# A change to a kernel

A Trainium2 kernel in raw Bass. Each change is traced through the code before it is run; then its result is given, and at the end why.

## The inputs

From the reference program:

~~~python
D_MODEL = 1024
BATCH = 1
SEQ = 512
DEPTH = 1
N_Q_HEADS = 16
N_KV_HEADS = 4
HEAD_DIM = 64
WINDOW = 128
ATTN_BLOCK = 128
ROPE_THETA = 500000.0
ROPE_DIM = HEAD_DIM // 4
HGRN_HEADS = 8
HGRN_DK = 128
HGRN_DV = 128
HGRN_CHUNK = 64
D_FF = 2816
ATTN_WIDTH = N_Q_HEADS * HEAD_DIM
KV_WIDTH = N_KV_HEADS * HEAD_DIM
HGRN_KWIDTH = HGRN_HEADS * HGRN_DK
HGRN_VWIDTH = HGRN_HEADS * HGRN_DV
IN_WIDTHS = (ATTN_WIDTH, KV_WIDTH, KV_WIDTH, HGRN_KWIDTH, HGRN_KWIDTH, HGRN_VWIDTH, HGRN_VWIDTH, D_MODEL, D_MODEL)
D_IN = sum(IN_WIDTHS)
DEEPNORM_ALPHA = (2 * DEPTH) ** 0.25
DEEPNORM_BETA = (8 * DEPTH) ** -0.25
LN_EPS = 1e-5
RMS_EPS = 1e-6
NEG_INF = -1e30
_first_inputs = first_inputs
_narrow_inputs = first_inputs
MIX_WIDTH = D_MODEL // 2
N_BRANCH = 4
EPS = 1e-6
RWKV_HEAD_DIM = 64
RWKV_HEADS = MIX_WIDTH // RWKV_HEAD_DIM
RWKV_DECAY_LORA = 64
RWKV_A_LORA = 64
RWKV_G_LORA = 128
RWKV_DECAY_SCALE = 0.6065306597
RWKV_GN_EPS = 64e-5
GLA_HEADS = 4
GLA_DV = MIX_WIDTH
def setup_inputs(seed=0):
    out = dict(first_inputs(seed))
    for name, value in second_inputs(seed + 1).items():
        if name != "x":
            out[name + "_2"] = value
    for name, value in third_inputs(seed + 2).items():
        if name != "x":
            out[name + "_3"] = value
    return out
def setup_inputs(seed=0):
    import zlib
    import numpy as np
    out = dict(_drawn_inputs(seed))
    spreads = {}
    factors = {'mlstm_i_bias_2': 200.0,
     'gm_ln_g_3': 25.336,
     'gm_ln_b_3': 27.659,
     'gm_b_s_3': 25.994,
     'fox_b_f_3': 46.544,
     'final_norm_g_3': 21.509,
     'ffn_norm_g_3': 3.215,
     'ffn_conv_b_3': 3.1,
     'fox_w_qkvf_3': 8.0,
     'fox_w_o_3': 8.0}
    for name, (base, spread) in spreads.items():
        noise = np.random.default_rng([zlib.crc32(name.encode()), seed]).standard_normal(out[name].shape)
        drawn = base * np.exp(spread * noise) if base else spread * noise
        out[name] = __import__('jax').numpy.asarray(drawn.astype(out[name].dtype))
    for name, factor in factors.items():
        out[name] = (out[name] * factor).astype(out[name].dtype)
    return out
~~~

## The kernel

This version passes the check below. Parts that the changes do not touch are left out, as marked.

~~~python
from contextlib import ExitStack
import math
import numpy as np
import concourse.bass as bass
from concourse import mybir
F32 = mybir.dt.float32
F32R = mybir.dt.float32r
ACT = mybir.ActivationFunctionType
ALU = mybir.AluOpType
AX_X = mybir.AxisListType.X
P = 128
S = 512
TT = S // P
D = 1024
DT = D // P
D_FF = 2816
FT = D_FF // P
# ... lines 18 to 38 left out
    for base in (0, 64):
# ... lines 40 to 53 left out
    for base in (0, 8, 64, 72):
# ... lines 55 to 82 left out
def room(nc, stack, name, shape, dtype):
    t = stack.enter_context(nc.sbuf_tensor(name, shape, dtype))
    fill = -((4 * math.prod(shape[1:]) + 31) // 32 * 32) % LINE // 4
    if fill:
        stack.enter_context(nc.sbuf_tensor(f"{name}_fill", [P, fill], dtype))
    return t
class Stage:
    def __init__(self, nc, name):
        self.nc, self.name, self.stack, self.sems = nc, name, ExitStack(), []
# ... lines 92 to 98 left out
    def sb(self, name, shape, dtype=F32):
        return room(self.nc, self.stack, f"{self.name}_{name}", shape, dtype)
    def ps(self, name, shape):
        return self.stack.enter_context(self.nc.psum_tensor(f"{self.name}_{name}", shape, F32))
    def sem(self, name):
        self.sems.append(self.stack.enter_context(self.nc.semaphore(f"{self.name}_{name}")))
        return self.sems[-1]
class InOrder:
    def __init__(self, eng, sem):
        self.eng, self.sem, self.base, self.n = eng, sem, 0, 0
# ... lines 109 to 116 left out
    def __init__(self, sem, names):
        self.sem, self.names = sem, names.split()
        assert len(set(self.names)) == len(self.names)
# ... lines 120 to 129 left out
    def __init__(self, sem, names, missing):
        self.sem, self.even = sem, names.split()
        self.odd = [n for n in self.even if n not in missing.split()]
        assert len(set(self.even)) == len(self.even)
# ... lines 134 to 148 left out
    def __init__(self, nc, table, column, ring):
        self.nc, self.table, self.column, self.ring = nc, table, column, ring
    def tab(self, name, part=P):
        at, width = TABLE_AT[name]
        return self.table[0:part, at:at + width]
    def col(self, name, i=0, n=1):
        at = COLUMN_AT[name] + i
        return self.column[:, bass.ds(at, n)]
class Pair:
    def __init__(self, make, name, shape, of=None):
        self.hi, self.lo = of or (make(f"{name}_hi", shape, F32R), make(f"{name}_lo", shape, F32R))
        self.value = self.hi.bitcast(F32) if hasattr(self.hi, "bitcast") else self.hi[:].bitcast(F32)
        self.ready = None
    def view(self):
        return Pair(None, None, None, (self.hi, self.lo))
    def comes(self, sem, base, step=1):
# ... lines 165 to 171 left out
class Ring:
    RAW, SLOTS = 2, 3
    LOADED, READY = 4, 2
    def __init__(self, nc, stack):
# ... lines 176 to 181 left out
        self.rounded, self.parted, self.used = (stack.enter_context(nc.semaphore(f"w_{n}")) for n in ("rounded", "parted", "used"))
        self.sources, self.taken, self.base, self.end = [], 0, 0, 0
# ... lines 184 to 193 left out
        self.base, self.end = self.end, self.taken
# ... lines 195 to 198 left out
        for sem in (*self.landed, self.rounded, self.parted, self.used):
# ... lines 200 to 258 left out
    def __init__(self, st, c, x, w_d, n, inbox, banks, bias=None):
        self.c, self.x, self.n, self.ring = c, x, n, c.ring
        self.inbox, self.banks, self.bias = inbox, banks, bias or {}
        self.per = len(inbox)
        self.moved = st.sem("moved")
        self.pieces = {}
    def add(self, r, m, source):
        self.pieces[r, m] = self.ring.add(source)
# ... lines 267 to 273 left out
    def tensor(self, pe, r, m, some=None):
        some = range(DT) if some is None else some
        if some[0] == 0:
            self.wait_moved(pe, (r - 1) * self.per + m - len(self.banks) + 1)
        self.ring.products(pe, self.pieces[r, m], self.banks[m % len(self.banks)], self.x, DT, some)
# ... lines 279 to 293 left out
def windowed(c, name, x, w_d, y, box, qb, kb, vb, sinks, next_inputs, following):
    nc = c.nc
    scale, pairs, units, wide = 0.125, DT, 8, 2 * P
    with Stage(nc, name) as st:
        st.sb("box_held", [P, 4, S])
        qz, kk, vz = st.sb("qz", [P, 2, 2, S]), st.sb("kk", [P, 2, S]), st.sb("vz", [P, 2, 2, TT, P])
        rq, out, prob, probT = st.sb("rq", [P, S]), st.sb("out", [P, S]), st.sb("prob", [P, 2, wide]), st.sb("probT", [P, 4, wide])
        ident_r, masks_r = st.sb("ident_r", [P, P], F32R), st.sb("masks_r", [P, 2, P], F32R)
        top, nmax, rsum, esink, rinv = (st.sb(n, [P, pairs * units]) for n in ("top", "nmax", "rsum", "esink", "rinv"))
        sc, tr, o, pj = st.ps("sc", [P, 3, S]), st.ps("tr", [P, 2, S]), st.ps("o", [P, S]), st.ps("pj", [P, 2, S])
        cleared, masked, moved, turned, cosined, spun, q_ready, k_ready, vturned, v_ready = (
            st.sem(n) for n in ("cleared", "masked", "moved", "turned", "cosined", "spun", "q_ready", "k_ready", "vturned", "v_ready"))
        scored, topped, scaled, maxed, sunk, exped, summed, inverted, normed, transposed, copied, weighed, stored, outed, parted = (
            st.sem(n) for n in ("scored", "topped", "scaled", "maxed", "sunk", "exped", "summed", "inverted", "normed", "transposed",
                                "copied", "weighed", "stored", "outed", "parted"))
# ... lines 309 to 311 left out
        bias = {"q": qb, "k": kb, "v": vb}
        tiles += [("next", m) for m in range(len(next_inputs))]
        pieces = [c.ring.add(w_d[4 + n]) for n in range(own)] + [c.ring.add(source) for source, _, _ in next_inputs]
        c.ring.follow(following)
        last = pairs * units
        halves = [slice(64 * h, 64 * h + 64) for h in range(2)]
# ... lines 318 to 327 left out
        for U in range(last):
# ... lines 329 to 352 left out
        with nc.Block() as block:
# ... lines 354 to 496 left out
            def _(dve):
# ... lines 498 to 507 left out
                def add(tile):
                    dve.wait_ge(spun, turns.index(tile) + 1)
                    kind, p = tile
                    if kind == "k":
                        dve.tensor_tensor(kk[:, p, :], box[:, home[tile], :], rq[:, :], ALU.add).then_inc(k_ready, 1)
                    else:
                        if p >= 2:
                            dve.wait_ge(scored, units * (p - 1))
                        for h in range(2):
                            dve.tensor_tensor(qz[halves[h], p % 2, h, :], box[halves[h], home[tile], :], rq[halves[h], :],
                                              ALU.add).then_inc(q_ready, 1)
                def wait_added(tile):
                    n = turns.index(tile)
                    for kind, sem in (("q", q_ready), ("k", k_ready)):
# ... lines 522 to 529 left out
                def maxima(U):
                    n = span(U)[1] * P
                    at = slice(U, U + 1)
                    dve.wait_ge(scored, U + 1)
                    dve.tensor_reduce(top[:, at], sc[:, U % 3, 0:n], AX_X, ALU.max).then_inc(topped, 1)
                    dve.wait_ge(topped, U + 1)
                    dve.tensor_scalar(top[:, at], top[:, at], scale, sinks(U // units, U % 2), ALU.mult, ALU.max).then_inc(scaled, 1)
# ... lines 537 to 553 left out
                for U in range(last):
                    if U % units == 2 and U > units:
                        split(U // units - 1)
# ... lines 557 to 560 left out
                        wait_added(extra[U])
                        spin(extra[U])
                        cosine(extra[U])
# ... lines 564 to 574 stand in the diff
        top, nmax, rsum, rinv = (st.sb(n, [P, pairs * units]) for n in ("top", "nmax", "rsum", "rinv"))
        sc, tr, o, pj = st.ps("sc", [P, 3, S]), st.ps("tr", [P, 2, S]), st.ps("o", [P, S]), st.ps("pj", [P, 2, S])
        rows_here = [st.sem(f"rows_here{q}") for q in range(2)]
        cleared, emptied, one, masked, q_ready, k_ready, v_moved, vturned, v_ready = (
            st.sem(n) for n in ("cleared", "emptied", "one", "masked", "q_ready", "k_ready", "v_moved", "vturned", "v_ready"))
        scored, topped, maxed, exped, inverted, normed, transposed, copied, weighed, stored, outed, parted = (
            st.sem(n) for n in ("scored", "topped", "maxed", "exped", "inverted", "normed", "transposed", "copied", "weighed",
                                "stored", "outed", "parted"))
        pieces = {(p, m): c.ring.add(w_d[p, :, m, :]) for p in range(1, pairs) for m in range(3)}
        c.ring.follow(following)
        last = pairs * units
        halves = [slice(64 * h, 64 * h + 64) for h in range(2)]
        ones = [slice(64 - 64 * h, 65 - 64 * h) for h in range(2)]
        def blocks(U):
# ... lines 589 to 597 left out
        def wait_slot(eng, p, n):
# ... lines 599 to 604 left out
            if p_ >= 0:
                if n_ == 0:
                    eng.wait_ge(v_ready, 2 * (p_ + 1))
                else:
                    eng.wait_ge(copied, units * p_ + n_)
        with nc.Block() as block:
            @block.sync
            def _(sp):
                def rows(p):
# ... lines 614 to 617 left out
                    else:
                        sp.wait_ge(scored, units * (p - 1))
                    for h in range(2):
                        sp.dma_start(kk[ones[h], p % 2, h, :], forget[2 * p + h:2 * p + h + 1, :]).then_inc(rows_here[p % 2], 16)
# ... lines 622 to 628 left out
            def _(pe):
                def fill(p, u):
                    for q, m, k in beside(p, u):
                        if k == 0:
                            if m == 0:
                                pe.wait_ge(k_ready, 2 * q)
                            elif m == 1 and q > 1:
                                pe.wait_ge(v_moved, q - 1)
# ... lines 637 to 639 left out
                def turn_values(p):
# ... lines 641 to 645 left out
                    done.then_inc(vturned, 1)
                def scores(U):
# ... lines 648 to 651 left out
                    if U % units == 0:
                        pe.wait_ge(rows_here[p % 2], 32 * (p // 2 + 1))
                        pe.wait_ge(q_ready, 2 * (p + 1))
                        pe.wait_ge(k_ready, 2 * (p + 1))
# ... lines 656 to 658 left out
                    pe.matmul(sc[:, U % 3, n - P:n], ident_r[:, :], mask_r[:, :], start=False, stop=True).then_inc(scored, 1)
# ... lines 660 to 677 left out
                for U in range(last):
# ... lines 679 to 683 left out
                    pe.wait_ge(normed, U + 1)
# ... lines 685 to 694 left out
            def _(pool):
                for h in range(2):
                    pool.memset(vz[:, 0, h, :, halves[1 - h]], 0.0).then_inc(emptied, 1)
                pool.wait_ge(emptied, 2)
                for h in range(2):
                    pool.memset(kk[halves[1 - h], 1, h, :], 0.0).then_inc(emptied, 1)
                    pool.memset(qz[halves[1 - h], 1, h, :], 0.0).then_inc(emptied, 1)
                pool.wait_ge(emptied, 6)
                for h in range(2):
                    pool.memset(vz[:, 1, h, :, halves[1 - h]], 0.0).then_inc(emptied, 1)
                pool.wait_ge(emptied, 8)
                c.ring.parts(pool)
# ... lines 707 to 728 stand in the diff
                        act.wait_ge(weighed, units // 2 * (p - 1))
                    turned = tr[:, slot(p, 0), :].rearrange("p (t f) -> p t f", t=TT)
                    for h in range(2):
                        act.activation(vz[:, p % 2, h, :, halves[h]], turned[:, :, halves[h]], ACT.Copy).then_inc(v_ready, 1)
                def exps(U):
                    n = blocks(U) * P
# ... lines 735 to 739 left out
                def norms(U):
                    n = blocks(U) * P
                    act.wait_ge(inverted, U + 1)
                    act.activation(prob[:, U % 2, 0:n], prob[:, U % 2, 0:n], ACT.Copy, scale=rinv[:, U:U + 1]).then_inc(normed, 1)
                def copies(U):
# ... lines 745 to 748 left out
                    act.activation(probT[:, U % 4, 0:n], tr[:, slot(U // units, U % units + 1), 0:n], ACT.Copy).then_inc(copied, 1)
                def store(p):
                    act.wait_ge(weighed, units // 2 * (p + 1))
                    if p:
                        act.wait_ge(parted, p)
                    act.activation(out[:, :], o[:, :], ACT.Copy).then_inc(stored, 1)
                for h in range(2):
                    act.activation(qz[halves[h], 0, h, :], box[halves[h], 0, :], ACT.Copy).then_inc(q_ready, 1)
# ... lines 757 to 760 left out
                for U in range(last):
                    p, u = U // units, U % units
# ... lines 763 to 765 left out
                        store(p - 1)
                    copies(U)
                    if U + 1 < last:
# ... lines 769 to 781 stand in the diff
                for tile in (kk, qz):
                    for h in range(2):
                        dve.memset(tile[halves[1 - h], 0, h, :], 0.0).then_inc(cleared, 1)
                for h in range(2):
                    dve.tensor_copy(kk[halves[h], 0, h, :], box[halves[h], 1, :]).then_inc(k_ready, 1)
                dve.tensor_copy(ident_r[:, :], c.tab("ident")).then_inc(masked, 1)
                dve.tensor_copy(mask_r[:, :], c.tab("mask_diag")).then_inc(masked, 1)
                def row_of_ones(q):
                    dve.wait_ge(*((emptied, 6) if q else (cleared, 4)))
                    for h in range(2):
                        dve.memset(qz[ones[h], q, h, :], 1.0).then_inc(one, 1)
# ... lines 793 to 797 left out
                def maxima(U):
                    n = blocks(U) * P
                    dve.wait_ge(scored, U + 1)
# ... lines 801 to 806 stand in the diff
                row_of_ones(0)
                maxima(0)
                maxima(1)
                row_of_ones(1)
                for U in range(last):
                    if U % units == 2 and U > units:
                        split(U // units - 1)
# ... lines 814 to 819 stand in the diff
def log_sigmoid_act(act, q, u, v):
    q(act.activation(u, v, ACT.Abs))
    q(act.activation(u, u, ACT.Exp, scale=-1.0))
    return act.activation(u, u, ACT.Ln, bias=1.0)
def causal_conv(dve, q, out, pad, taps, weight, bias, done=None):
# ... lines 825 to 832 left out
    def __init__(self, st, **per):
        self.per = per
        self.sems = {name: st.sem(name) for name in per}
# ... lines 836 to 840 left out
def rwkv(c, name, x, w_d, up_d, y, lora, keep, kept, spare, gate_d, part_out, pad, following):
    nc = c.nc
    with Stage(nc, name) as st:
# ... lines 844 to 851 left out
        tri, inv, part, level = spare
# ... lines 853 to 862 left out
        ring, gate_left = c.ring, st.sem("gate_left")
# ... lines 864 to 1202 left out
    def __init__(self, c, st, on_pool=False):
        self.c, self.st, self.ring, self.on_pool = c, st, c.ring, on_pool
        self.acc, self.stat = st.ps("acc", [P, self.BANKS, S]), st.ps("stat", [P, 2, S])
        self.done = st.sem("done")
        self.achain, self.dchain = st.sem("achain"), st.sem("dchain")
        self.tiles, self.bank, self.holder = 0, 0, [0] * self.BANKS
# ... lines 1209 to 1215 left out
    def __init__(self, bank, x, source, kt, k0=0, start=True, stop=True):
        self.bank, self.x, self.source, self.kt, self.k0, self.start, self.stop = bank, x, source, kt, k0, start, stop
# ... lines 1218 to 1220 left out
class Linear:
    def __init__(self, flow, name, tiles, together=1):
        self.flow, self.c, self.name, self.together = flow, flow.c, name, together
        self.first, self.n = flow.tiles, len(tiles)
        flow.tiles += len(tiles)
        self.pieces, self.banks, self.freed, self.ends = [], [], [], []
        for t, pieces in enumerate(tiles):
# ... lines 1228 to 1236 left out
    def sem(self, name):
        return self.flow.st.sem(f"{self.name}_{name}")
    def acc(self, t, bank=0):
        return self.flow.acc[:, self.banks[t][bank], :]
    def tensor(self, pe, after=None):
# ... lines 1242 to 1258 left out
    def scalar(self, act):
        for s, t, p in self.pieces:
            if s + 1 == self.ends[t]:
                self.act_epilogue(act, t)
            self.flow.ring.round(act, s + Ring.SLOTS)
    def vector(self, dve, q):
        for s, t, p in self.pieces:
            if s + 1 == self.ends[t]:
                self.dve_epilogue(dve, q, t)
            self.flow.rest(dve, s + Ring.SLOTS)
    def parity(self, t):
        return (self.first + t) % 2
    def wait_made(self, eng, t):
        eng.wait_ge(self.flow.ring.used, self.ends[t])
# ... lines 1273 to 1275 left out
    def finish(self, ins):
        ins.then_inc(self.flow.done, 1)
class SwiGLU(Linear):
    def __init__(self, flow, name, w_d, x, hidden, n, gate, together=1):
        super().__init__(flow, name, [[Piece(part, x, w_d[t, :, part, :], DT) for part in range(2)] for t in range(n)], together)
        self.hidden, self.gate, self.gated = hidden, gate, self.sem("gated")
        hidden.comes(flow.done, self.first)
# ... lines 1283 to 1293 left out
    def __init__(self, flow, name, w_d, x, hidden, n, rs, pad, gate, conv, gate_w, gate_b, val_w=None, val_b=None):
        super().__init__(flow, name, [[Piece(part, x, w_d[t, :, part, :], DT) for part in range(2)] for t in range(n)])
        self.hidden, self.rs, self.pad, self.gate, self.conv = hidden, rs, pad, gate, conv
        self.taps = [(gate_w, gate_b, gate)] + ([(val_w, val_b, conv)] if val_w else [])
        self.padded, self.tapped, self.convolved, self.gated = (self.sem(n) for n in ("padded", "tapped", "convolved", "gated"))
        hidden.comes(flow.done, self.first)
# ... lines 1300 to 1344 left out
    def __init__(self, flow, name, w_d, branch, gates, so_far, pair):
        super().__init__(flow, name, [row_pieces(0, branch, w_d[t], DT) for t in range(DT)])
        self.gates, self.so_far, self.pair = gates, so_far, pair
        pair.comes(flow.done, self.first)
# ... lines 1349 to 1351 left out
        gate, sum_ = self.gates[:, t, :], self.so_far[:, t, :]
# ... lines 1353 to 1358 left out
    def __init__(self, flow, name, w_d, src, kt, x, alpha, total, squares, sq, landed=None):
        super().__init__(flow, name, [row_pieces(0, src, w_d[t], kt) for t in range(DT)])
        self.landed = landed
        self.x, self.alpha, self.total, self.squares, self.sq = x, alpha, total, squares, sq
        self.squared, self.summed = self.sem("squared"), self.sem("summed")
# ... lines 1364 to 1382 left out
    def __init__(self, flow, name, before, x, rs, small, g, b, pair=None, sq=None):
        self.flow, self.name, self.before, self.x, self.pair, self.rs, self.small = flow, name, before, x, pair, rs, small
        self.g, self.b, self.sq = g, b, sq
        self.first = flow.tiles
# ... lines 1387 to 1389 left out
        self.stated, self.msq, self.varied, self.rooted, self.centred, self.scaled, self.normed, self.hid, self.squared, self.summed = (
            flow.st.sem(f"{name}_{n}") for n in
            ("stated", "msq", "varied", "rooted", "centred", "scaled", "normed", "hid", "squared", "summed"))
    def tensor(self, pe):
        f, before, ones = self.flow, self.before, self.flow.c.tab("ones")
# ... lines 1395 to 1450 left out
    def __init__(self, flow, name, w_d, src, kt, x, squares, sq, g=None, pair=None, gf=None, squares_f=None, landed=None):
        super().__init__(flow, name, [row_pieces(0, src, w_d[t], kt) for t in range(DT)])
        self.landed = landed
        self.x, self.squares, self.sq, self.g, self.pair, self.gf, self.squares_f = x, squares, sq, g, pair, gf, squares_f
# ... lines 1455 to 1497 left out
    def __init__(self, flow, name, before, squares, rs, count, width=D, bank=0):
        self.flow, self.before, self.squares, self.rs, self.count, self.width = flow, before, squares, rs, count, width
        self.bank = bank
        self.stated, self.varied, self.rooted = (flow.st.sem(f"{name}_{n}") for n in ("stated", "varied", "rooted"))
    def tensor(self, pe):
        f = self.flow
        pe.wait_ge(self.before.summed, self.count)
        pe.matmul(f.stat[:, 0, :], f.c.tab("ones"), self.squares[:, :], start=True, stop=True).then_inc(self.stated, 1)
    def scalar(self, act, q):
        act.preload_act_table_set("natural_log_exp_and_others")
        act.wait_ge(self.varied, 1)
        q(act.activation(self.rs[:, :], self.rs[:, :], ACT.Ln))
        act.activation(self.rs[:, :], self.rs[:, :], ACT.Exp, scale=-0.5).then_inc(self.rooted, 1)
    def vector(self, dve):
        dve.wait_ge(self.stated, 1)
        dve.tensor_scalar(self.rs[:, :], self.flow.stat[:, self.bank, :], 1.0 / self.width, 1e-6, ALU.mult, ALU.add).then_inc(self.varied, 1)
        dve.wait_ge(self.rooted, 1)
class RootTwice:
    def __init__(self, flow, name, before, r1, rs):
        self.flow, self.before, self.r1, self.rs = flow, before, r1, rs
        self.stated, self.varied, self.rooted, self.ready = (
            flow.st.sem(f"{name}_{n}") for n in ("stated", "varied", "rooted", "ready"))
    def tensor(self, pe):
        f = self.flow
        pe.wait_ge(self.before.summed, 2 * (DT - 1))
        pe.matmul(f.stat[:, 0, :], f.c.tab("ones"), self.before.squares[:, :], start=True, stop=True)
        pe.matmul(f.stat[:, 1, :], f.c.tab("ones"), self.before.squares_f[:, :], start=True, stop=True).then_inc(self.stated, 1)
    def scalar(self, act, q):
        act.preload_act_table_set("natural_log_exp_and_others")
        for n, out in enumerate((self.r1, self.rs)):
            act.wait_ge(self.varied, n + 1)
            q(act.activation(out[:, :], out[:, :], ACT.Ln))
            act.activation(out[:, :], out[:, :], ACT.Exp, scale=-0.5).then_inc(self.rooted, 1)
    def vector(self, dve, q):
        f, r1, rs = self.flow, self.r1, self.rs
# ... lines 1533 to 1541 left out
class Normalise:
    def __init__(self, flow, name, x, n, rs, g, pair, tmp):
        self.flow, self.x, self.n, self.rs, self.g, self.pair, self.tmp = flow, x, n, rs, g, pair, tmp
        self.first = flow.tiles
        flow.tiles += n
        pair.comes(flow.done, self.first)
        self.scaled, self.hid = flow.st.sem(f"{name}_scaled"), flow.st.sem(f"{name}_hid")
    def scalar(self, act):
        for k in range(self.n):
            act.wait_ge(self.scaled, k + 1)
            act.activation(self.pair.hi[:, k, :], self.tmp[:, k % 2, :], ACT.Copy, scale=self.g(k)).then_inc(self.hid, 1)
# ... lines 1553 to 1564 left out
class Scaled(Linear):
    def __init__(self, flow, name, w_d, x, n, out, rs=None, tmp=None, func=None, together=1):
        super().__init__(flow, name, [row_pieces(0, x, w_d[t], DT) for t in range(n)], together)
        self.rs, self.out, self.tmp, self.func, self.made = rs, out, tmp, func, self.sem("made")
# ... lines 1569 to 1572 left out
    def dve_epilogue(self, dve, q, t):
# ... lines 1574 to 1576 left out
        out = self.tmp[:, t % 2, :] if self.func else self.out[:, t, :]
        if self.rs is None:
            self.finish(dve.tensor_copy(out, self.acc(t)))
# ... lines 1580 to 1594 stand in the diff
    def __init__(self, flow, name, x, landed, pair):
        self.x, self.landed, self.pair = x, landed, pair
        self.hid, self.parted = flow.st.sem(f"{name}_hid"), flow.st.sem(f"{name}_parted")
        pair.comes(self.parted, 0)
    def scalar(self, act, k):
        act.wait_ge(self.landed[k // 2], 16)
        act.activation(self.pair.hi[:, k, :], self.x[:, k, :], ACT.Copy).then_inc(self.hid, 1)
    def vector(self, dve, k):
        dve.wait_ge(self.hid, k + 1)
        dve.tensor_tensor(self.pair.lo[:, k, :], self.x[:, k, :], self.pair.value[:, k, :], ALU.subtract).then_inc(self.parted, 1)
class Values:
    CHUNKS, PIECES = 4, 4
    def __init__(self, flow, name, w_d, x, rs, column, v, rows):
        self.flow, self.x, self.rs, self.column, self.v, self.rows = flow, x, rs, column, v, rows
# ... lines 1609 to 1621 left out
    def acc(self, r, t):
        return self.flow.acc[:, self.banks[TT * r + t], :]
# ... lines 1624 to 1633 left out
    def tensor(self, pe, after=None):
        f, ring = self.flow, self.flow.ring
        for r in range(self.CHUNKS):
            for j in range(self.PIECES):
# ... lines 1638 to 1649 left out
                last.then_inc(ring.used, 1)
# ... lines 1651 to 1678 left out
class Gate:
# ... lines 1680 to 1699 left out
    def acc(self, m):
        return self.flow.acc[:, self.banks[m], :]
# ... lines 1702 to 1731 left out
    def scalar(self, act, q):
# ... lines 1733 to 1740 left out
        for m in range(self.n):
            act.wait_ge(self.gated, m + 1)
            act.activation(self.pair.hi[:, m, :], self.mixed[:, m % 2, :], ACT.Copy).then_inc(self.hid, 1)
# ... lines 1744 to 1754 left out
    def vector(self, dve, q):
# ... lines 1756 to 1766 left out
        for m in range(self.n):
# ... lines 1768 to 1771 left out
            mixed = self.mixed[:, m % 2, :]
# ... lines 1773 to 1775 left out
            dve.tensor_tensor(mixed, self.u[:, m, :], mixed, ALU.mult).then_inc(self.gated, 1)
# ... lines 1777 to 1779 left out
class Squares:
    def __init__(self, flow, name, x, n, squares, sq):
        self.x, self.n, self.squares, self.sq = x, n, squares, sq
        self.squared, self.summed = flow.st.sem(f"{name}_squared"), flow.st.sem(f"{name}_summed")
    def scalar(self, act):
        for k in range(self.n):
            if k >= 3:
                act.wait_ge(self.summed, k - 2)
            act.activation(self.sq[:, k % 2, :] if k else self.squares[:, :], self.x[:, k, :], ACT.Square).then_inc(self.squared, 1)
    def vector(self, dve):
        for k in range(1, self.n):
            dve.wait_ge(self.squared, k + 1)
            if k >= 2:
# ... lines 1793 to 1806 stand in the diff
        q(act.activation(row, row, ACT.Exp, scale=-1.0))
# ... lines 1808 to 1820 stand in the diff
        self.total, self.squares, self.sq = sb("total", [P, S]), sb("squares", [P, S]), sb("sq", [P, 2, S])
        self.rs, self.small = rs, sb("small", [P, S])
class Side:
    def __init__(self, c, st, banks, on_pool=False):
        self.c, self.st, self.banks, self.ring, self.on_pool = c, st, banks, c.ring, on_pool
        self.moved, self.gathered = st.sem("moved"), st.sem("gathered")
        self.pieces, self.free, self.n_moved, self.n_gathered, self.gates = [], [], 0, 0, []
# ... lines 1828 to 1920 left out
    def __init__(self, side, name, low, y):
        self.side, self.c, self.name, self.low, self.y = side, side.c, name, low, y
        self.inputs, self.beside = [], []
    def sem(self, name):
        return self.side.st.sem(f"{self.name}_{name}")
# ... lines 1926 to 2162 left out
    def __init__(self, side, name, low, y, sb, inbox, unopened):
        self.pre, self.fup = sb("pre", [P, S]), sb("fup", [P, 2, P])
        super().__init__(side, name, low, y, sb, inbox, side.c.col("gla_ng"))
        self.fup_landed, self.risen, self.opened, self.unopened = self.sem("fup_landed"), self.sem("risen"), self.sem("opened"), unopened
# ... lines 2167 to 2202 left out
    def __init__(self, side, name, y, sb, inbox):
        super().__init__(side, name, None, y, sb, inbox, side.c.col("hg_ng"))
        self.lbc, self.olb, self.lower = sb("lbc", [P, 8]), sb("olb", [P, 8]), self.sem("lower")
# ... lines 2206 to 2467 left out
class MergeLast(Linear):
    def __init__(self, flow, name, w_d, branch, kt, gates, so_far, pair, last):
        super().__init__(flow, name, [[Piece(0, branch, w_d[t, :, D:D + kt * P], kt)] for t in range(DT)])
        self.gates, self.so_far, self.pair, self.last = gates, so_far, pair, last
        pair.comes(flow.done, self.first)
    def act_epilogue(self, act, t):
        pass
    def dve_epilogue(self, dve, q, t):
        part, late = self.gates[t], t - (DT - self.last.n)
# ... lines 2477 to 2483 left out
def branches(nc, c, a, xn, y_0, y_1, y_2, y_s, part, low, gates, inbox_a, inbox_b, following):
    with Stage(nc, "br") as st:
# ... lines 2486 to 2503 left out
        def ask(branch, h):
# ... lines 2505 to 2509 left out
            outs = pair_outs if h % 2 == 0 else []
# ... lines 2511 to 2623 left out
def first_ffn(c, a, x, xn, hidden, gate, sums, box, following):
    nc = c.nc
    with Stage(nc, "s1") as st:
        f = Flow(c, st)
        x_landed, landed = [st.sem(f"x_landed{n}") for n in range(4)], st.sem("landed")
        given, normed = xn.view(), xn.view()
# ... lines 2630 to 2633 left out
        biases = [c.col("att_qb", 0), c.col("att_qb", 1), c.col("att_kb", 0), c.col("att_vb", 0)]
# ... lines 2635 to 2684 left out
def second_ffn(c, a, x, xn, y_h, part, gates, merged, hidden, gate, sums, low, pad, following):
    nc = c.nc
    with Stage(nc, "s2") as st:
        f = Flow(c, st)
        normed2, normed = xn.view(), xn.view()
# ... lines 2690 to 2694 left out
        ln3 = LayerNorm(f, "ln3", down, x, sums.rs, sums.small, lambda k: c.col("ln3_g", k), lambda k: c.col("ln3_b", k),
                        sq=sums.sq)
        root = Root(f, "rn1", ln3, None, sums.rs, 0, bank=1)
        norm = Normalise(f, "mix2", x, DT, sums.rs, lambda k: c.col("mix2_g", k), normed, gate)
# ... lines 2699 to 2744 left out
class Scratch:
    def __init__(self, sb):
        self.pad, self.gate, self.conv = sb("pad", [P, 4, S + 2]), sb("gate", [P, 2, S]), sb("conv", [P, 2, S])
        self.gains = sb("gains", [P, DT])
        self.squares, self.squares_f, self.sq = self.conv[:, 0, :], self.conv[:, 1, :], self.gate
class Mixer3:
    def __init__(self, sb):
        self.u, self.v = sb("u", [P, 2 * DT, S]), sb("v", [P, 2 * DT, TT, P])
        self.wsum, self.shift, self.r1 = sb("wsum", [P, 2, S]), sb("shift", [P, 2 * DT, P]), sb("r1", [P, S])
# ... lines 2754 to 2764 stand in the diff
        norm_s = Normalise(f, "sdn", y_s, 4, rs, col("sd_ng"), y_n, w.gate)
        x_back = [st.sem(f"x_back{k}") for k in range(DT)]
        last_gates = Scaled(f, "gt3", a["mg2_w"][6:, 3, :, 0:D], xn, 2, gates[1][:, 2:4, :], tmp=w.pad[:, 2:4, 2:], func=ACT.Sigmoid)
        mg = MergeLast(f, "mg3", a["mg2_w"][:, 3], y_n, 4, [gates[t // 4][:, t % 4, :] for t in range(DT)], part, merged, last_gates)
        wo = Residual(f, "wo2", a["wo2"], merged, DT, x, w.squares, w.sq, col("ffn2_g"), raw2, landed=x_back)
        root2 = Root(f, "rn2", wo, w.squares, rs, DT - 1)
        up = ConvGLU(f, "f3u", a["f3_up"], raw2, hidden, FT, rs, w.pad, w.gate, w.conv,
                     lambda i, t: c.col("ffn2_cw", i * 2 * FT + t), col("ffn2_cb"),
                     lambda i, t: c.col("ffn2_cw", i * 2 * FT + FT + t), col("ffn2_cb", FT))
        down = Residual(f, "f3d", a["f3_down"], hidden, FT, x, w.squares, w.sq, lambda k: w.gains[:, k:k + 1], raw3,
                        col("fin2_g"), w.squares_f)
        root3 = RootTwice(f, "rn3", down, m.r1, rs)
        gmu = Scaled(f, "gmu", a["gm_u"], raw3, 2 * DT, m.u, rs, w.gate, ACT.Gelu_apprx_tanh)
        gmv = Values(f, "gmv", a["gm_v"], raw3, rs, m.column, m.v, m.rows)
        gms = Gate(f, "gms", m.v, m.rows, m.u, [w.pad[:, h, 2:] for h in (0, 1)], [w.pad[:, h, 2:] for h in (2, 3)],
                   m.wsum, m.shift, m.mean, m.rstd, m.off, w.gate, mixed)
        gmo = Residual(f, "gmo", a["gm_out"], mixed, 2 * DT, x, w.squares, w.sq, col("ffn3_g"), raw4)
# ... lines 2782 to 2792 stand in the diff
            @block.sync
            def _(sp):
                for k in range(DT):
                    sp.dma_start(x[:, k, :], kept[:, k, :]).then_inc(x_back[k], 16)
# ... lines 2797 to 2802 left out
            def _(pe):
# ... lines 2804 to 2808 left out
                gmu.tensor(pe, {0: root3.tensor, 3: lambda pe: gmv.turn(pe, root3)})
                gmv.tensor(pe, {(0, 3): lambda pe: gms.sum_rows(pe, gmv)})
                gms.tensor(pe)
# ... lines 2812 to 2819 stand in the diff
                q = InOrder(act, f.achain)
                c.ring.round_first(act)
# ... lines 2822 to 2834 left out
                gmo.scalar(act)
                root4.scalar(act, q)
# ... lines 2837 to 2843 stand in the diff
            def _(pool):
                ring.rests(pool)
            @block.vector
            def _(dve):
# ... lines 2848 to 2850 left out
                q(dve.tensor_tensor(w.gains[:, :], c.col("fin2_g", 0, DT), c.col("mix3_g", 0, DT), ALU.mult))
# ... lines 2852 to 2868 left out
                gmo.vector(dve, q)
                root4.vector(dve)
# ... lines 2871 to 2877 stand in the diff
    nc = c.nc
    with Stage(nc, "s4") as st:
        f = Flow(c, st)
        finished, stored = st.sem("finished"), st.sem("stored")
        raw = xn.view()
        wo = Residual(f, "foxo", a["fox_o"], y, DT, x, w.squares, w.sq, lambda k: c.col("ffn3_g", DT + k), raw)
        root = Root(f, "n1", wo, w.squares, rs, DT - 1)
        up = ConvGLU(f, "g1u", a["g1_up"], raw, hidden, 16, rs, w.pad, w.gate, w.conv,
# ... lines 2886 to 2925 left out
def build(nc, a, out_d):
    with ExitStack() as keep:
        def sb(name, shape, stack=keep):
            return room(nc, stack, name, shape, F32)
        def pair(name, tiles_, stack):
            return Pair(lambda n, shape, dtype: stack.enter_context(nc.sbuf_tensor(n, shape, dtype)), name, [P, tiles_, S])
        keep.enter_context(nc.sbuf_tensor("first_fill", [P, 8], F32))
        table, column = sb("table", [P, TABLE_WIDTH]), sb("column", [P, COLUMN_WIDTH])
        ring = Ring(nc, keep)
        with ExitStack() as s:
            spare = [s.enter_context(nc.sbuf_tensor(f"rw_{n}", [P, 2, TT, P], F32)) for n in ("tri", "inv", "part", "level")]
        x, kept = sb("x", [P, DT, S]), nc.dram_tensor("kept", (P, DT, S), F32).ap()
        c = Ctx(nc, table, column, ring)
        with ExitStack() as blocks:
            xn, rs = pair("xn", DT, blocks), sb("rs", [P, S], blocks)
            with ExitStack() as s:
                sb("y_held", [P, 2 * DT * S], s)
                box_a = sb("box_a", [P, 4, S], s)
            with ExitStack() as s:
                sb("low_held", [P, (4 + 2 * 4 + DT) * S], s)
                pad = sb("rw_pad", [P, 3, S + 1], s)
            with ExitStack() as s:
                hidden = pair("hidden1", FT, s)
                sums, gate = Sums(lambda n, shape: sb(f"{n}1", shape, s), rs), sb("gate1", [P, 2, S], s)
                first_ffn(c, a, x, xn, hidden, gate, sums, box_a, [a["att_w"][n] for n in range(4, 8)])
            with ExitStack() as s:
                with ExitStack() as s2:
                    gates_h = sb("gates_h", [P, DT, S], s2)
                with ExitStack() as s2:
                    merged_hi = s2.enter_context(nc.sbuf_tensor("merged1_hi", [P, DT, S], F32R))
# ... lines 2956 to 2969 left out
                with ExitStack() as s2:
                    merged_lo = s2.enter_context(nc.sbuf_tensor("merged1_lo", [P, DT, S], F32R))
                merged = Pair(None, None, None, (merged_hi, merged_lo))
            with ExitStack() as s:
                half = lambda n: s.enter_context(nc.sbuf_tensor(n, [P, FT, S], F32R))
                hidden_hi = half("hidden2_hi")
                sums = Sums(lambda n, shape: sb(f"{n}2", shape, s), rs)
                hidden = Pair(None, None, None, (hidden_hi, half("hidden2_lo")))
            with ExitStack() as s:
# ... lines 2979 to 2984 left out
                y_0 = pair("y_0", 4, s)
                part = sb("part", [P, DT, S], s)
# ... lines 2987 to 2989 left out
                with ExitStack() as s2:
                    y_s, late = sb("y_ssd", [P, 4, S], s2), sb("gates_late", [P, 4, S], s2)
                y_1 = pair("y_1", 4, s)
                with ExitStack() as s2:
                    inboxes = [sb(f"inbox_{n}", [P, 2064], s2) for n in "ab"]
                    gates = [low, late]
# ... lines 2996 to 2998 left out
                with ExitStack() as s2:
                    merged = pair("merged2", DT, s2)
            with ExitStack() as s:
                hidden = pair("hidden3", FT, s)
            with ExitStack() as s:
                m = Mixer3(lambda n, shape: sb(n, shape, s))
            with ExitStack() as s:
                mixed = pair("mixed", 2 * DT, s)
            with ExitStack() as s:
                hidden0 = pair("hidden40", 2 * DT, s)
# ... lines 3009 to 3019 stand in the diff
                last_ffn(c, a, x, xn, y, hidden, w, rs, out_d)
        ring.clear()
def lay_out(i):
# ... lines 3023 to 3054 left out
    gates = [tiles(ga), tiles(gh)]
    outs = [tiles(i["w_proj_attn"][0][order]), tiles(i["w_proj_hgrn"][0])]
# ... lines 3057 to 3149 left out
~~~

## The check

Each version is built for the chip and then run in the instruction-level simulator with its race detector on. The run must end, and the outputs must be finite and agree with the reference within bounds. A version can fail by a data race, a semaphore race, a deadlock, NaN or inf, wrong values, a read of memory that it has not written, or a refusal by the build. The simulator fills memory that was never written with NaN and refuses most reads of bytes that still belong to an earlier tile. The race detector takes semaphore waits and drains, with what follows from them, as order. Queue order serves between TensorE's matmuls and transposes, except in the row-tile case below; on another engine it does not order a compute instruction's write after an earlier compute instruction's read, whatever the distance. It also counts as data races, when nothing orders them, two engines on one PSUM bank and 32-partition quadrant, reads included; two matmuls from different row tiles of one tiling mode into one bank and quadrant; and two Pool instructions in which different Q7 cores both read or both write the same 16 partitions, the cores being counted from each operand's start partition. A wait on an engine's compute instruction covers its earlier compute instructions. Most reads of SBUF or PSUM bytes last written under another tensor's name are refused, padding included.

## Change 1, to the kernel above

~~~diff
--- before.py
+++ after.py
@@ -564,11 +564,11 @@
                     if U - 1 in extra and extra[U - 1][0] != "v":
                         add(extra[U - 1])
                 split(pairs - 1)
-def forgetting(c, name, x, w_d, y, forget, box, following):
+def forgetting(c, name, x, w_d, y, forget, rs, box, following):
     nc = c.nc
     scale, pairs, units = 0.125, DT, 8
     with Stage(nc, name) as st:
-        st.sb("box_held", [P, 3, S])
+        st.sb("box_held", [P, 4, S])
         qz, kk, vz = st.sb("qz", [P, 2, 2, S]), st.sb("kk", [P, 2, 2, S]), st.sb("vz", [P, 2, 2, TT, P])
         out, prob, probT = st.sb("out", [P, S]), st.sb("prob", [P, 2, S]), st.sb("probT", [P, 4, S])
         ident_r, mask_r = st.sb("ident_r", [P, P], F32R), st.sb("mask_r", [P, P], F32R)
@@ -707,22 +707,6 @@
             @block.scalar
             def _(act):
                 act.preload_act_table_set("exp_and_others")
-                def queries(p):
-                    act.wait_ge(c.ring.used, pieces[p, 0] + 1)
-                    if p >= 2:
-                        act.wait_ge(scored, units * (p - 1))
-                    for h in range(2):
-                        act.activation(qz[halves[h], p % 2, h, :], pj[halves[h], 3 * p % 2, :], ACT.Copy).then_inc(q_ready, 1)
-                def keys(p):
-                    act.wait_ge(c.ring.used, pieces[p, 1] + 1)
-                    if p >= 2:
-                        act.wait_ge(scored, units * (p - 1))
-                    for h in range(2):
-                        act.activation(kk[halves[h], p % 2, h, :], pj[halves[h], (3 * p + 1) % 2, :], ACT.Copy).then_inc(k_ready, 1)
-                def values(p):
-                    act.wait_ge(c.ring.used, pieces[p, 2] + 1)
-                    act.wait_ge(vturned, p)
-                    act.activation(box[:, 2, :], pj[:, (3 * p + 2) % 2, :], ACT.Copy).then_inc(v_moved, 1)
                 def place(p):
                     act.wait_ge(vturned, p + 1)
                     if p >= 2:
@@ -769,13 +753,6 @@
                         norms(U + 1)
                     if U + 2 < last:
                         exps(U + 2)
-                    if p + 1 < pairs:
-                        if u == 1:
-                            queries(p + 1)
-                        if u == 3:
-                            keys(p + 1)
-                        if u == 7:
-                            values(p + 1)
                 store(pairs - 1)
             @block.vector
             def _(dve):
@@ -801,6 +778,24 @@
                     dve.tensor_reduce(top[:, U:U + 1], sc[:, U % 3, 0:n], AX_X, ALU.max).then_inc(topped, 1)
                     dve.wait_ge(topped, U + 1)
                     dve.tensor_scalar(nmax[:, U:U + 1], top[:, U:U + 1], -scale, None, ALU.mult).then_inc(maxed, 1)
+                def queries(p):
+                    dve.wait_ge(c.ring.used, pieces[p, 0] + 1)
+                    if p >= 2:
+                        dve.wait_ge(scored, units * (p - 1))
+                    for h in range(2):
+                        dve.tensor_tensor(qz[halves[h], p % 2, h, :], pj[halves[h], 3 * p % 2, :], rs[halves[h], :],
+                                          ALU.mult).then_inc(q_ready, 1)
+                def keys(p):
+                    dve.wait_ge(c.ring.used, pieces[p, 1] + 1)
+                    if p >= 2:
+                        dve.wait_ge(scored, units * (p - 1))
+                    for h in range(2):
+                        dve.tensor_tensor(kk[halves[h], p % 2, h, :], pj[halves[h], (3 * p + 1) % 2, :], rs[halves[h], :],
+                                          ALU.mult).then_inc(k_ready, 1)
+                def values(p):
+                    dve.wait_ge(c.ring.used, pieces[p, 2] + 1)
+                    dve.wait_ge(vturned, p)
+                    dve.tensor_tensor(box[:, 2, :], pj[:, (3 * p + 2) % 2, :], rs[:, :], ALU.mult).then_inc(v_moved, 1)
                 def invert(U):
                     dve.wait_ge(exped, U + 1)
                     dve.reciprocal(rinv[:, U:U + 1], rsum[:, U:U + 1]).then_inc(inverted, 1)
@@ -814,6 +809,14 @@
                     invert(U)
                     if U + 2 < last:
                         maxima(U + 2)
+                    p, u = U // units, U % units
+                    if p + 1 < pairs:
+                        if u == 2:
+                            queries(p + 1)
+                        if u == 4:
+                            keys(p + 1)
+                        if u == 7:
+                            values(p + 1)
                 split(pairs - 1)
 def pick_row(dve, c, out, row):
     return dve.tensor_scalar(out, c.tab("ones"), c.table[:, bass.ds(row + TABLE_AT["ident"][0], 1)], None, ALU.mult)
@@ -1580,15 +1583,17 @@
         else:
             self.finish(dve.tensor_tensor(out, self.acc(t), self.rs[:, :], ALU.mult))
 class Inputs(Linear):
-    def __init__(self, flow, name, sources, x, outs, biases=None, together=1):
+    def __init__(self, flow, name, sources, x, outs, biases=None, together=1, rs=None):
         super().__init__(flow, name, [row_pieces(0, x, source, DT) for source in sources], together)
-        self.outs, self.biases = outs, biases
+        self.outs, self.biases, self.rs = outs, biases, rs
     def act_epilogue(self, act, t):
         pass
     def dve_epilogue(self, dve, q, t):
         self.wait_made(dve, t)
         if self.biases:
             self.finish(dve.tensor_scalar(self.outs[t], self.acc(t), self.biases[t], None, ALU.add))
+        elif self.rs is not None:
+            self.finish(dve.tensor_tensor(self.outs[t], self.acc(t), self.rs[:, :], ALU.mult))
         else:
             self.finish(dve.tensor_copy(self.outs[t], self.acc(t)))
 class Split:
@@ -1793,14 +1798,14 @@
                 dve.wait_ge(self.summed, k - 1)
             dve.tensor_tensor(self.squares[:, :], self.squares[:, :], self.sq[:, k % 2, :], ALU.add).then_inc(self.summed, 1)
 class ForgetRows(Linear):
-    def __init__(self, flow, name, w_d, x, out, row, neg, bias):
+    def __init__(self, flow, name, w_d, x, rs, out, row, neg, bias):
         super().__init__(flow, name, [row_pieces(0, x, w_d, DT)])
-        self.out, self.row, self.neg, self.bias = out, row, neg, bias
-        self.biased, self.least, self.soft, self.q = (self.sem(n) for n in ("biased", "least", "soft", "q"))
+        self.rs, self.out, self.row, self.neg, self.bias = rs, out, row, neg, bias
+        self.rowed, self.biased, self.least, self.soft, self.q = (self.sem(n) for n in ("rowed", "biased", "least", "soft", "q"))
     def act_epilogue(self, act, t):
         q, row = InOrder(act, self.q), self.row
-        self.wait_made(act, t)
-        act.activation(row, self.acc(t), ACT.Identity, bias=self.bias).then_inc(self.biased, 1)
+        act.wait_ge(self.rowed, 1)
+        act.activation(row, row, ACT.Identity, bias=self.bias).then_inc(self.biased, 1)
         act.wait_ge(self.least, 1)
         act.preload_act_table_set("natural_log_exp_and_others")
         q(act.activation(row, row, ACT.Abs))
@@ -1808,13 +1813,15 @@
         act.activation(row, row, ACT.Ln, bias=1.0).then_inc(self.soft, 1)
     def dve_epilogue(self, dve, q, t):
         row, neg, out = self.row, self.neg, self.out
+        self.wait_made(dve, t)
+        dve.tensor_tensor(row, self.acc(t), self.rs[:, :], ALU.mult).then_inc(self.rowed, 1)
         dve.wait_ge(self.biased, 1)
         dve.tensor_scalar(neg, row, 0.0, None, ALU.min).then_inc(self.least, 1)
         dve.wait_ge(self.soft, 1)
         q(dve.tensor_tensor(neg, neg, row, ALU.subtract))
         q(dve.tensor_scalar(neg, neg, -8.0, None, ALU.mult))
         q(dve.memset(row, 1.0))
-        q(dve.memset(out[:, :], 0.0))
+        q(dve.memset(out, 0.0))
         self.finish(dve.tensor_tensor_scan(out[0:16, :], row[0:16, :], neg[0:16, :], 0.0, ALU.mult, ALU.add))
 class Sums:
     def __init__(self, sb, rs):
@@ -2754,11 +2761,11 @@
         self.column, self.rows = sb("column_rs", [P, TT, 1]), sb("rows", [P, TT, 24])
         self.mean, self.rstd = sb("mean", [P, TT, 2]), sb("rstd", [P, TT, 1])
         self.off = sb("off", [P, TT, 1])
-def mixer_end(c, a, x, xn, y, y_s, part, gates, merged, hidden, w, m, mixed, hidden0, rs, kept, box, following):
+def mixer_end(c, a, x, xn, y, y_s, part, gates, merged, hidden, w, m, mixed, hidden0, rs, kept, box, forget, following):
     nc = c.nc
     with Stage(nc, "s3") as st:
         f = Flow(c, st, on_pool=True)
-        y_n, raw2, raw3, raw4, normed = y.view(), xn.view(), xn.view(), xn.view(), xn.view()
+        y_n, raw2, raw3, raw4, raw5 = y.view(), xn.view(), xn.view(), xn.view(), xn.view()
         col = lambda name, at=0: (lambda k: c.col(name, at + k))
         squares_s = Squares(f, "sds", y_s, 4, w.squares, w.sq)
         root_s = Root(f, "sdr", squares_s, w.squares, rs, 3, 4 * P)
@@ -2782,11 +2789,10 @@
         root4 = Root(f, "n0", gmo, w.squares, rs, DT - 1)
         up0 = ConvGLU(f, "g0u", a["g0_up"], raw4, hidden0, 16, rs, w.pad, w.gate, w.conv,
                       lambda i, t: c.col("ffn3_cw", i * 16 + t), col("ffn3_cb"))
-        down0 = Residual(f, "g0d", a["g0_down"], hidden0, 16, x, w.squares, w.sq)
+        down0 = Residual(f, "g0d", a["g0_down"], hidden0, 16, x, w.squares, w.sq, col("mix3_g", DT), raw5)
         root5 = Root(f, "m1", down0, w.squares, rs, DT - 1)
-        norm = Normalise(f, "m1n", x, DT, rs, col("mix3_g", DT), normed, w.gate)
-        fr = ForgetRows(f, "fr", a["fox_f"], normed, rs, w.gate[:, 0, :], w.gate[:, 1, :], c.col("fox_fb"))
-        first = Inputs(f, "fox0", [a["fox_w"][0, :, m, :] for m in range(3)], normed, [box[:, m, :] for m in range(3)])
+        fr = ForgetRows(f, "fr", a["fox_f"], raw5, rs, forget, w.gate[:, 0, :], w.gate[:, 1, :], c.col("fox_fb"))
+        first = Inputs(f, "fox0", [a["fox_w"][0, :, m, :] for m in range(3)], raw5, [box[:, m, :] for m in range(3)], rs=rs)
         ring = c.ring
         ring.follow(following)
         with nc.Block() as block:
@@ -2812,8 +2818,7 @@
                 gmo.tensor(pe)
                 up0.tensor(pe, {0: root4.tensor})
                 down0.tensor(pe)
-                root5.tensor(pe)
-                fr.tensor(pe)
+                fr.tensor(pe, {0: root5.tensor})
                 first.tensor(pe)
             @block.scalar
             def _(act):
@@ -2837,7 +2842,6 @@
                 up0.scalar(act)
                 down0.scalar(act)
                 root5.scalar(act, q)
-                norm.scalar(act)
                 fr.scalar(act)
                 first.scalar(act)
             @block.gpsimd
@@ -2871,7 +2875,6 @@
                 up0.vector(dve, q)
                 down0.vector(dve, q)
                 root5.vector(dve)
-                norm.vector(dve)
                 fr.vector(dve, q)
                 first.vector(dve, q)
 def last_ffn(c, a, x, xn, y, hidden, w, rs, out_d):
@@ -3009,11 +3012,11 @@
             with ExitStack() as s:
                 sb("held3", [P, 2 * FT * S], s)
                 w = Scratch(lambda n, shape: sb(f"{n}3", shape, s))
-                mixer_end(c, a, x, xn, y_0, y_s, part, gates, merged, hidden, w, m, mixed, hidden0, rs, kept, box_a,
+                mixer_end(c, a, x, xn, y_0, y_s, part, gates, merged, hidden, w, m, mixed, hidden0, rs, kept, box_a, box_a[:, 3, :],
                           [a["fox_w"][1, :, m, :] for m in range(3)] + [a["fox_w"][2, :, 0, :]])
             with ExitStack() as s:
                 y = pair("y_fox", DT, s)
-                forgetting(c, "fox", xn, a["fox_w"], y, rs, box_a, [a["fox_o"][t] for t in range(4)])
+                forgetting(c, "fox", xn, a["fox_w"], y, box_a[:, 3, :], rs, box_a, [a["fox_o"][t] for t in range(4)])
             with ExitStack() as s:
                 hidden = pair("hidden41", 2 * DT, s)
                 w = Scratch(lambda n, shape: sb(f"{n}4", shape, s))
~~~

### Trace

1. Hunks in order.
 - `forgetting`: gains `rs`; `box_held` grows from 3 to 4 rows of S.
 - Act: `queries`, `keys`, `values` and their calls at u = 1, 3, 7 go.
 - DVE: the same three appear as `tensor_tensor` of `pj` by `rs`, called at u = 2, 4, 7; same semaphores `q_ready`, `k_ready`, `v_moved`.
 - `Inputs`: optional `rs` multiply.
 - `ForgetRows`: DVE scales the accumulator into `row`, new semaphore `rowed`; Act adds the bias in place; `out` is an access pattern.
 - `mixer_end`: `down0` gets a gain and `raw5`; `norm` (Normalise) goes from all engines; `root5.tensor` is nested in `fr.tensor`.
 - `build`: `forget` becomes `box_a[:, 3, :]` in place of `rs`.

2. Where does `box_a[:, 3, :]` lie? `box_a` sits behind `y_held`, 2·8·512 = 8192 floats, so rows 0..3 are floats 8192..10239 past `rs`, row 3 being 9728..10239. In `forgetting`, `y_fox` is 2·8·512 = 8192 floats, and `box_held` then covers 8192..10239 with four rows. With three rows `qz` would have begun at 9728, on top of the forget rows; the enlarged `[P, 4, S]` prevents it. Growth is 2 KiB in a stage far smaller than those with `hidden1` (2·22·512 floats).

3. In `mixer_end` the same bytes belong to `hidden0`: hi is 0..8191, lo 8192..16383, so row 3 is lo tile 3. Does the memset of `out` race with `down0` on PE? The DVE first runs `self.wait_made(dve, t)`, a wait on `ring.used` for the end of `fr`; its PE products follow all of `down0`'s in queue order, and a wait on an instruction covers earlier ones. The memset comes after that, so `hidden0` is dead. `first` writes rows 0..2 later on the same terms. `held3` reserves the region without writing it.

4. Who writes `forget` before its read? `q(dve.memset(out, 0.0))` fills 128 rows, the scan writes rows 0..15, both under the name `box_a`. The SP reads `forget[2 * p + h:...]`, rows 0..15 for p = 0..7, in the next stage, under the same name. `values` writes only row 2, so row 3 holds throughout.

5. `rs` is now read where it was once overwritten. `root5.vector` ends at `dve.wait_ge(self.rooted, 1)`, so DVE holds the finished value before `fr.vector` and `first.vector`. Nothing in `fr` writes `rs` any more, and `last_ffn` rewrites it only in a later stage. `rs` belongs to `blocks`, so it is alive in `forgetting`. It comes from a ones matmul, so each partition has the same per-token value; scaling `[P, S]` tiles of projections by it equals normalising the input first, with `mix3_g` put in by `down0`.

6. `raw5` shares `xn` with `raw4`. Does `down0` overwrite `xn` while `up0` reads it? `down0`'s accumulator exists only after PE has gone through `up0`'s products, and the epilogue handles the finished accumulator. The body of `Residual` is left out, but `gmo` passes the same arguments with `raw4`, including `g` and `pair`, so the call fits the signature; DVE/Act detail there is unseen.

7. `w.gate` is also `sq`. Before, `norm` used it between; now DVE writes `row` = `gate[:, 0]` straight after `root5`. The last DVE read of `sq` is the seventh sum. PE's `wait_ge(self.before.summed, 7)` precedes the matmul raising `stated`, on which `root5.vector` waits, so DVE's own reads are completed for both halves, `neg` = `gate[:, 1]` included.

8. `fr` handshake: DVE writes `row`, `rowed` = 1; Act waits 1, adds bias in place, `biased` = 1; DVE waits, takes the min, `least` = 1; Act waits, then Abs, Exp, Ln; `soft` = 1; DVE waits and goes on. Every crossing is ordered. The accumulator is now read by DVE alone, and `finish` comes later, so its bank is not released early.

9. Can nesting `root5.tensor` hang? PE issues `fr`'s products, which need `raw5` complete, then the stat matmul, which needs `summed` = 7; both come from `down0`'s epilogue on DVE and Act, ahead of `root5` there. `fr.vector` follows `root5.vector`, so DVE waits `stated` and then `used`, in PE's order. The left-out body of `Linear.tensor` decides where key 0 falls; either side of tile 0 is free of a cycle. `up0.tensor(pe, {0: root4.tensor})` uses the same form.

10. Could the DVE blocks in `forgetting` deadlock? Take p = 0. `queries(1)` stands after `invert(2)` and `maxima(4)`. While it waits, Act can finish `norms(2)`, giving `normed` = 3, and stall at `norms(3)`; PE passes U = 2 and stalls at `normed` 4. The old Act block at U = 1 stood after `norms(2)`: also `normed` = 3. The limit is identical. `keys(1)` at U = 4: `normed` = 5, as in the old block at U = 3. `values(1)` at U = 7: `normed` = 8 against 9 before, so PE gets no further than U = 8. The piece map `beside` is left out, but it is called `fill(p, u)` for this pair's u up to 7, so the third piece precedes U = 8's wait. `maxima(9)` before `values(1)` asks for `scored` = 10; the old `exps(9)` before it asked the same. For p = 1, at U = 10, `split(0)` comes first and asks for Act's store of pair 0, whose PE work needs `v_moved` 1, given at U = 7. For p = 7 no call is made.

11. Are the moved writes ordered? `queries(1)` writes `qz` slot 1 on `halves[h]`; Pool's zeros are on `halves[1 - h]` and `row_of_ones` is in the other half too, so they are disjoint. `queries(2)` waits `scored` 8, all of pair 0. `values(p)` waits `vturned` p before rewriting box row 2. The PSUM banks alternate: piece (q,0) waits `k_ready` 2q, so bank parity 3q is free of DVE's read of (q−1,1); piece (q,1) waits `v_moved` q−1. The wait for (q,2) is in lines left out; its counter is still raised at the read.

12. `q_ready` now has two incrementers: Act twice at the start, DVE afterwards. Can PE's wait for 2 be met by DVE? `queries(1)` follows `maxima(0)`, which waits `scored`, raised after PE passed that wait. So it cannot. `k_ready` is all DVE.

13. Operands: each `tensor_tensor` has one PSUM input, one SBUF input, equal start partitions (0 or 64), and SBUF output. The Trainium skill on PSUM allows VectorE at most one tensor input there, which holds.

14. The riskiest new access is the forget row over `hidden0`'s lo half, closed by `self.wait_made(dve, t)` and kept afterwards by `st.sb("box_held", [P, 4, S])`. What remains is the unseen `beside` and `Linear.tensor`. No fault was found; the forecast is a pass.

Verdict before the run: it passes the check (chance of passing: 83 in 100).

### Result

The version passed the check. It also gave the right result on a Trainium2 chip.

## Why change 1 passed

A near version was refused by the build:

~~~text
AssertionError: ran out of SBUF while allocating tensor hg_gate (dt.float32[128, 2, 512]); need 4096B, have 2368B (base=226976, top=229344)
  line 2590, in recurrence: side.allocate()
  line 1838, in allocate: self.gate = self.st.sb("gate", [P, 2, S])
  line 100, in sb: return room(self.nc, self.stack, f"{self.name}_{name}", shape, dtype)
  line 84, in room: t = stack.enter_context(nc.sbuf_tensor(name, shape, dtype))
~~~

From that version to this one:

~~~diff
--- before.py
+++ after.py
@@ -569,5 +569,5 @@
     scale, pairs, units = 0.125, DT, 8
     with Stage(nc, name) as st:
-        st.sb("box_held", [P, 3, S])
+        st.sb("box_held", [P, 4, S])
         qz, kk, vz = st.sb("qz", [P, 2, 2, S]), st.sb("kk", [P, 2, 2, S]), st.sb("vz", [P, 2, 2, TT, P])
         out, prob, probT = st.sb("out", [P, S]), st.sb("prob", [P, 2, S]), st.sb("probT", [P, 4, S])
@@ -1822,5 +1822,5 @@
         q(dve.tensor_scalar(neg, neg, -8.0, None, ALU.mult))
         q(dve.memset(row, 1.0))
-        q(dve.memset(out[:, :], 0.0))
+        q(dve.memset(out, 0.0))
         self.finish(dve.tensor_tensor_scan(out[0:16, :], row[0:16, :], neg[0:16, :], 0.0, ALU.mult, ALU.add))
 class Sums:
@@ -2942,5 +2942,4 @@
         with ExitStack() as blocks:
             xn, rs = pair("xn", DT, blocks), sb("rs", [P, S], blocks)
-            forget = sb("forget", [P, S], blocks)
             with ExitStack() as s:
                 sb("y_held", [P, 2 * DT * S], s)
@@ -3014,9 +3013,9 @@
                 sb("held3", [P, 2 * FT * S], s)
                 w = Scratch(lambda n, shape: sb(f"{n}3", shape, s))
-                mixer_end(c, a, x, xn, y_0, y_s, part, gates, merged, hidden, w, m, mixed, hidden0, rs, kept, box_a, forget,
+                mixer_end(c, a, x, xn, y_0, y_s, part, gates, merged, hidden, w, m, mixed, hidden0, rs, kept, box_a, box_a[:, 3, :],
                           [a["fox_w"][1, :, m, :] for m in range(3)] + [a["fox_w"][2, :, 0, :]])
             with ExitStack() as s:
                 y = pair("y_fox", DT, s)
-                forgetting(c, "fox", xn, a["fox_w"], y, forget, rs, box_a, [a["fox_o"][t] for t in range(4)])
+                forgetting(c, "fox", xn, a["fox_w"], y, box_a[:, 3, :], rs, box_a, [a["fox_o"][t] for t in range(4)])
             with ExitStack() as s:
                 hidden = pair("hidden41", 2 * DT, s)
~~~

The forget rows now live in `box_a[:, 3, :]`, bytes that `hidden0` also covers: 8192 + 3·512 = float 9728 after `rs`, in the lo half's tile 3. The place could break twice. The memset of `out` could overtake `down0`'s reads; `self.wait_made(dve, t)` comes before it, and PE issues `fr`'s products after `down0`'s. Then the attention stage could lay `qz` over the rows; `st.sb("box_held", [P, 4, S])` keeps floats 8192 to 10239 reserved after `y_fox`, whereas three rows would start `qz` at 9728.

The near version avoided this overlay with `forget = sb("forget", [P, S], blocks)`, alive through every stage under `blocks`. It costs 512·4 = 2048 bytes per partition. The message says `hg_gate` needs 4096 bytes and has 2368 (229344 − 226976), a shortfall of 1728. Taking away `forget` frees 2048, which more than covers that; the remaining margin, about 320 bytes at that allocation, is inferred, since `LINE` and the other allocations are not printed. The rule, from the message and `sb`'s scope, is that a tensor in the outer stack is charged to stages that never use it.

The trace in hindsight. The words "in PE's order" in step 9 do not fit: the step itself puts `fr`'s products, which raise `used`, before the matmul that raises `stated`, while DVE waits for `stated` first; this still makes no cycle. Steps 2 to 4 decided it: where row 3 lies, `wait_made` before the memset, and the fourth row of `box_held`. They treat the overlay as a risk only; the near run adds that a separate tensor did not fit in the `recurrence` stage. Step 2's "far smaller" recounts: without fills, the attention stage has 20480 floats after `rs`, against 26112 with `hidden1`, its sums and `gate1`. Steps 6, 9, 10 and 11 rested in part on left-out lines (`Residual`, `Linear.tensor`, `beside`, the wait for the third piece of a pair); the pass settles those doubts for the checker, and the chip gave the right result.

To carry over. When a buffer moves into a reused region to save space, check that the last reader of the old bytes is waited for and that the next stage still reserves them. When one is added to an outer stack, add its bytes to the tightest stage inside that stack.
